# A change to a kernel

A Trainium2 kernel in raw Bass for eight cores. Each change is traced through the code before it is run; then its result is given, and at the end why.

## The inputs

From the reference program:

~~~python
D_MODEL = 1024
BATCH = 8
SEQ = 2048
DEPTH = 2
DEC_BATCH = 128
DEC_SEQ = 1
GM_HEADS = 4
GM_HEAD_DIM = D_MODEL // 8
GM_WIDTH = GM_HEADS * GM_HEAD_DIM
GM_CHUNK = 128
ML_HEADS = 4
ML_HEAD_DIM = D_MODEL // 8
ML_WIDTH = ML_HEADS * ML_HEAD_DIM
ML_CONV = 4
ML_CHUNK = 64
D_MIX = GM_WIDTH + ML_WIDTH
N_IN = 2 * GM_WIDTH + 2 * ML_WIDTH + 2 * ML_HEADS
MEM_TOKENS = 256
XA_HEADS = 4
XA_HEAD_DIM = D_MODEL // XA_HEADS
D_FF = 4 * D_MODEL
EPS = 1e-6
NEG = -1e30
def setup_inputs(seed: int = 0) -> dict:
    key = jax.random.key(seed)
    ks = iter(jax.random.split(key, 48))
    f32 = jnp.float32
    nrm = lambda shape, s: s * jax.random.normal(next(ks), shape, f32)
    gain = lambda shape: 1.0 + nrm(shape, 0.02)
    H, Dh = ML_HEADS, ML_HEAD_DIM
    return {
        "x_prompt": nrm((BATCH, SEQ, D_MODEL), 1.0),
        "x_sample": nrm((DEC_BATCH, DEC_SEQ, D_MODEL), 1.0),
        "mem_prompt": nrm((BATCH, MEM_TOKENS, D_MODEL), 1.0),
        "cache_mem_k": nrm((DEPTH, DEC_BATCH, MEM_TOKENS, XA_HEADS, XA_HEAD_DIM), 1.0),
        "cache_mem_v": nrm((DEPTH, DEC_BATCH, MEM_TOKENS, XA_HEADS, XA_HEAD_DIM), 1.0),
        "state_C": nrm((DEPTH, DEC_BATCH, H, Dh, Dh), 0.1),
        "state_n": nrm((DEPTH, DEC_BATCH, H, Dh), 0.1),
        "state_m": 2.0 + nrm((DEPTH, DEC_BATCH, H), 0.5),
        "state_conv": nrm((DEPTH, DEC_BATCH, ML_CONV - 1, ML_WIDTH), 1.0),
        "norm_mix_g": gain((DEPTH, D_MODEL)),
        "w_in": nrm((DEPTH, D_MODEL, N_IN), D_MODEL ** -0.5),
        "gm_v_norm_g": gain((DEPTH, GM_WIDTH)),
        "gm_ws": nrm((DEPTH, GM_HEADS, GM_CHUNK, GM_CHUNK), GM_CHUNK ** -0.5),
        "gm_bs": 1.0 + nrm((DEPTH, GM_HEADS, GM_CHUNK), 0.1),
        "ml_conv_w": nrm((DEPTH, ML_CONV, ML_WIDTH), 0.5),
        "ml_conv_b": nrm((DEPTH, ML_WIDTH), 0.01),
        "ml_wq": nrm((DEPTH, H, Dh, Dh), Dh ** -0.5),
        "ml_wk": nrm((DEPTH, H, Dh, Dh), Dh ** -0.5),
        "ml_wv": nrm((DEPTH, H, Dh, Dh), Dh ** -0.5),
        "ml_b_i": nrm((DEPTH, H), 0.1),
        "ml_b_f": jnp.linspace(3.0, 6.0, H, dtype=f32)[None, :] + nrm((DEPTH, H), 0.1),
        "ml_out_norm_g": gain((DEPTH, ML_WIDTH)),
        "ml_skip": 1.0 + nrm((DEPTH, ML_WIDTH), 0.1),
        "w_out": nrm((DEPTH, D_MIX, D_MODEL), D_MIX ** -0.5),
        "norm_mem_g": gain((DEPTH, D_MODEL)),
        "w_ck": nrm((DEPTH, D_MODEL, D_MODEL), D_MODEL ** -0.5),
        "w_cv": nrm((DEPTH, D_MODEL, D_MODEL), D_MODEL ** -0.5),
        "norm_xa_g": gain((DEPTH, D_MODEL)),
        "w_cq": nrm((DEPTH, D_MODEL, D_MODEL), D_MODEL ** -0.5),
        "w_co": nrm((DEPTH, D_MODEL, D_MODEL), D_MODEL ** -0.5),
        "norm_ffn_g": gain((DEPTH, D_MODEL)),
        "w_up": nrm((DEPTH, D_MODEL, D_FF), D_MODEL ** -0.5),
        "w_down": nrm((DEPTH, D_FF, D_MODEL), D_FF ** -0.5),
        "norm_f_g": gain((D_MODEL,)),
    }
~~~

## The kernel

This version passes the check below. Parts that the changes do not touch are left out, as marked.

~~~python
import math
from contextlib import ExitStack
import numpy as np
import concourse.bass as bass
import concourse.mybir as mybir
from concourse.bass_utils import run_bass_kernel_spmd
F32 = mybir.dt.float32
BF16 = mybir.dt.bfloat16
AF = mybir.ActivationFunctionType
ALU = mybir.AluOpType
AX = mybir.AxisListType
NCORES = 8
DEPTH = 2
# ... lines 14 to 23 left out
GT = 2
# ... lines 25 to 27 left out
IN_SPECS = [
# ... lines 29 to 39 left out
    ("norm_ffn_g", [DEPTH, D]), ("w_up", [DEPTH, D, DFF]), ("w_down", [DEPTH, DFF, D]),
# ... lines 41 to 72 left out
class Steps:
# ... lines 74 to 80 left out
    def inc(self, ins, l, name):
        self.done += 1
        assert self.done == self.at(l, name), name
        ins.then_inc(self.sem, 1)
def v4(ap, n=128):
    return ap.rearrange("p (h x) -> p h x", h=4)
def bc4(ap, r, n=128):
    return ap.unsqueeze(2).to_broadcast([r, 4, n])
def build_nc():
    nc = bass.Bass("TRN2", target_bir_lowering=False)
    I = {n: nc.dram_tensor(n, s, F32, kind="ExternalInput").ap() for n, s in IN_SPECS}
    O = {n: nc.dram_tensor(n, s, F32, kind="ExternalOutput").ap() for n, s in OUT_SPECS}
    with ExitStack() as top:
        def sem(name):
            return top.enter_context(nc.semaphore(name))
        base = 16640
        end = 229344
        place = [base]
        def sb(name, shape, dt, where=place):
            nbytes = int(np.prod(shape[1:])) * mybir.dt.size(dt)
            t = nc.alloc_sbuf_tensor_at(name, shape, dt, offset=where[0])
            where[0] += (nbytes + 31) // 32 * 32
            assert where[0] <= end, (name, where[0])
            return t
        xP = sb("xP", [128, NT, D], F32)
        xS = sb("xS", [NS, D], F32)
        identf = sb("identf", [128, 128], F32)
        identb = sb("identb", [128, 128], BF16)
        maskst = sb("maskst", [128, 128], F32)
        onesf = sb("onesf", [128, 128], F32)
        onesb = sb("onesb", [1, 128], BF16)
        selb = sb("selb", [128, 16, 16], F32)
        gbc = sb("gbc", [128, D], F32)
        hn = sb("hn", [128, 2, D], BF16)
        nst = sb("nst", [128, 8, 2], F32)
# ... lines 116 to 122 stand in the diff
        wv = sb("wv", [128, 4, 128], BF16, pl)
        kvo_at = [pl[0]]
        gvbc = sb("gvbc", [128, 512], F32, pl)
        pcol = sb("pcol", [128, 28], F32, pl)
        bif = sb("bif", [4, 4], F32, pl)
# ... lines 128 to 134 stand in the diff
        hT = sb("hT", [128, 3, 8, GW], BF16, pl)
        uT_at = pl[0]
        uT = sb("uT", [128, 4, GW], BF16, pl)
        vtok = sb("vtok", [128, GT, 512], BF16, pl)
        vg = sb("vg", [128, 2, 512], F32, pl)
        cacc_at = pl[0]
        cacc = sb("cacc", [128, 4, GW], F32, pl)
        kvo_at.append(pl[0])
        tht = sb("tht", [128, 4, GW], BF16, pl)
        xmb_at = pl[0]
        xmb = sb("xmb", [128, 4, GW], BF16, pl)
        par_at = []
        caT, sigo, qT, kT, Ktok = [], [], [], [], []
        for p in range(2):
            par_at.append(pl[0])
            caT.append(sb("caT%d" % p, [128, 4, GW], BF16, pl))
            sigo.append(sb("sigo%d" % p, [128, 4, GW], BF16, pl))
            qT.append(sb("qT%d" % p, [128, 4, GW], BF16, pl))
            kT.append(sb("kT%d" % p, [128, 4, GW], BF16, pl))
            Ktok.append(sb("Ktok%d" % p, [128, GT, 512], BF16, pl))
# ... lines 155 to 160 stand in the diff
        ST = sb("ST", [128, 4, 128], BF16, pl)
        mend = sb("mend", [3, 512], F32, [hct_at])
        nend = sb("nend", [4, 128], F32, [hct_at + 2048])
        Cst = sb("Cst", [128, 2, 2, 129], F32, pl)
        Cbf = sb("Cbf", [128, 2, 2, 129], BF16, pl)
        Em = sb("E", [128, 2, 4, 8], F32, pl)
        small = sb("small", [128, 2, 8, 2, 2], F32, pl)
        vst = sb("vst", [128, GT, 2], F32, pl)
        emf = sb("emf", [128, 2, 2], F32, pl)
        nflat = sb("nflat", [128, 2, 2], F32, pl)
        Gd = sb("Gd", [4, 4, GT], F32, pl)
        mc = sb("mc", [4, 1], F32, pl)
# ... lines 173 to 180 stand in the diff
        hTs = sb("hTs", [128, 8, 32], BF16, pl)
        uvs = sb("uvs", [128, 2, 128], F32, pl)
        xms = sb("xms", [128, 128], F32, pl)
        os_ = sb("os", [128, 128], F32, pl)
        zg = sb("zg", [128, 2], F32, pl)
        gs = sb("gs", [128, 24], F32, pl)
        zj = sb("zj", [128, 128], F32, pl)
        assert pl[0] <= uT_at
        pl = [uT_at]
        memt = sb("memt", [128, 2, D], F32, pl)
        assert pl[0] <= cacc_at
        pl = [cacc_at]
        rb = sb("rb", [128, 8, 128], F32, pl)
        assert pl[0] <= xmb_at
        pl = [xmb_at]
        cs = sb("cs", [128, 3, 128], F32, pl)
        n0 = sb("n0", [128, 128], F32, pl)
        assert pl[0] <= par_at[0]
        mnT = sb("mnT", [128, 8, MEM], BF16, [hT_at])
        pl = [keep]
        Wck = sb("Wck", [128, 8, D], BF16, pl)
        Wcv = sb("Wcv", [128, 8, D], BF16, pl)
        assert pl[0] <= hT_at
        C0a = sb("C0a", [128, 2, 2, 4, 128], F32, [par_at[0]])
        kvo = [sb("kvo%d" % i, [128, 512], F32, [a]) for i, a in enumerate(kvo_at)]
        C0b = sb("C0b", [128, 2, 2, 4, 128], F32, [uT_at])
        C0t = [C0a[:, 0], C0a[:, 1], C0b[:, 0], C0b[:, 1]]
        qmask = sb("qmask", [128, 4, R, R], F32, [hT_at + 8 * GW * 2])
        pl = [par_at[0] + 8192]
        mask32 = sb("mask32", [128, 32], F32, pl)
        hsum = sb("hsum", [128, 128], F32, pl)
        m0 = sb("m0", [128, 1], F32, pl)
        par = sb("par", [128, 5], F32, pl)
        prod = sb("prod", [128, 4, 128], F32, pl)
        s1 = sb("s1", [128, 128], F32, pl)
        th = sb("th", [128, 128], F32, pl)
        ca0 = sb("ca0", [128, 128], F32, pl)
        cask = sb("cask", [128, 128], F32, pl)
        cxb = sb("cxb", [128, 2, 128], BF16, pl)
        cxT = sb("cxT", [128, 2, 128], BF16, pl)
        qvk = sb("qvk", [128, 3, 128], F32, pl)
        wv_s = sb("wv_s", [128, 128], F32, pl)
        kk = sb("kk", [128, 128], F32, pl)
        vn = sb("vn", [128, 128], F32, pl)
        dg = sb("dg", [128, 128], F32, pl)
        decbc = sb("decbc", [128, 128], F32, pl)
        wvm = sb("wvm", [128, 4, 128], F32, pl)
# ... lines 228 to 239 stand in the diff
        sqf = sb("sqf", [128, 2, D], BF16, [mvT_at])
        mkT = sb("mkT", [128, 8, MEM], BF16, [hT_at])
# ... lines 242 to 248 stand in the diff
        pT = sb("pT", [128, 2, R, 4], F32, pl)
        att_s = sb("att_s", [128, 256], BF16, pl)
        attTs = sb("attTs", [128, 8, R], BF16, pl)
# ... lines 252 to 258 stand in the diff
        qb = sb("qb", [128, 2, D], F32, pl)
        Pm = sb("Pm", [128, 2, 4, R, R], F32, pq)
        Pun = sb("Pun", [128, 2, 2, MEM], F32, pl)
        Pn = sb("Pn", [128, 2, 4, MEM], BF16, pl)
        PTs = sb("PTs", [128, 2, 8, 128], BF16, pl)
        hq_s = sb("hq_s", [R, D], F32, pl)
        scT = sb("scT", [128, 2, R, 4], F32, pl)
        nsta_at = pl[0]
        nsta = sb("nsta", [128, 33, 2], F32, pl)
        assert pl[0] <= early_at
        hqd = nc.dram_tensor("hqd", [DEPTH, R, D], F32, kind="Internal").ap()
        pl = [arena]
# ... lines 271 to 280 stand in the diff
        PSB = PS[:, 3:5, :].rearrange("p a (b x) -> p a b x", b=2)
        PSC = PS[:, 5:7, :].rearrange("p a (b x) -> p a b x", b=2)
        PH = PS[:, 3, :].bitcast(BF16).rearrange("p (a h x) -> p a h x", a=2, h=4)[:, 0]
        s_bar = sem("stage_end")
        s_const = sem("constants_set")
        s_constv = sem("identb_set")
        s_x = [sem("x_loaded%d" % i) for i in range(NG)]
        s_xs = sem("xs_loaded")
        s_gbc = sem("gain_loaded")
        s_ss = sem("norm_sumsq")
        s_r0 = sem("norm_mean")
        s_rs = sem("norm_rstd")
        s_hn = sem("norm_scaled")
        s_hnT = sem("norm_transposed")
        s_hT = sem("norm_copied_out")
        s_win = {c: sem("win_loaded_%s" % c) for c in "gxuvo"}
        s_wsm = sem("wqkv_loaded")
        s_wout = sem("wout_loaded")
        s_mixc = sem("mixer_rows_loaded")
        s_prep = sem("mixer_prep_pe")
        s_prepv = sem("mixer_prep_dve")
        s_prepp = sem("mixer_prep_pool")
        s_rfull = sem("ring_filled")
        s_rf = [sem("ring_emptied%d" % i) for i in range(2)]
        s_vss = sem("v_sumsq")
        s_vr0 = sem("v_mean")
        s_vrs = sem("v_rstd")
        s_vtok = sem("v_normed")
        s_halo = sem("conv_halo_kept")
        s_xmb = sem("xm_bf16")
        s_sk = sem("skip_scaled")
        s_cv = sem("conv_tap")
        s_th = sem("conv_tanh")
# ... lines 314 to 384 left out
        s_ffull = sem("ffn_ring_filled")
        s_ff = [sem("ffn_ring_emptied%d" % i) for i in range(6)]
        s_aT = sem("ffn_squared")
        s_yo = sem("y_scaled")
        s_yst = [sem("y_stored%d" % i) for i in range(2)]
        N_MIX, N_MIXS, N_MEM, N_ATTS, N_ATT, N_FFN, N_PER = 0, 16, 17, 19, 20, 36, 53
# ... lines 391 to 397 left out
        for it in range(18):
            if it + 4 < 16:
                SQ.append(it + 4)
            if it >= 3:
                SQ.append(16 + it - 3)
# ... lines 403 to 423 left out
        def pool_rstd(e, n, rows):
            ns = nslot(n, rows)
            e.wait_ge(s_ss, sq_at(n) + 1)
            e.tensor_scalar(out=ns[:, 1:2], in0=ns[:, 0:1], scalar1=1.0 / D, scalar2=EPS,
                            op0=ALU.mult, op1=ALU.add).then_inc(s_r0, 1)
            e.wait_ge(s_r0, sq_at(n) + 1)
            e.tensor_tensor(out=ns[:, 1:2], in0=ns[:, 1:2], in1=mhalf[0:rows, 0:1],
                            op=ALU.pow).then_inc(s_rs, 1)
# ... lines 432 to 465 left out
        def pe_mixN(e, l, g, j, halves=(0, 1)):
            pe_transpose(e, l * N_PER + N_MIX + GT * g + j, 128, halves)
        def pe_mixA(e, l, g):
# ... lines 469 to 477 left out
            e.wait_ge(s_hT, 2 * (l * N_PER + N_MIX + GT * g + GT))
# ... lines 479 to 507 left out
            for c in range(2):
# ... lines 509 to 517 left out
                if g + 1 < NG:
                    pe_mixN(e, l, g + 1, 0, (c,))
# ... lines 520 to 526 left out
            for c in range(2):
# ... lines 528 to 542 left out
                if g + 1 < NG:
                    pe_mixN(e, l, g + 1, 1, (c,))
# ... lines 545 to 650 left out
        def act_mixN(e, l, g, j, halves=(0, 1)):
            n = l * N_PER + N_MIX + GT * g + j
            act_copy_out(e, n, hT[:, g % 3, :, j * 128:(j + 1) * 128], 128, halves)
        def act_mixsq(e, l, g, j):
            if l == 0:
                e.wait_ge(s_x[g], 16)
            act_sumsq(e, l * N_PER + N_MIX + GT * g + j, xP[:, GT * g + j, :], 128)
        def act_mixA(e, l, g):
# ... lines 659 to 684 left out
            for c in range(2):
# ... lines 686 to 688 left out
                if g + 1 < NG:
                    act_mixsq(e, l, g + 1, c)
# ... lines 691 to 772 left out
        def dve_prep(e, l):
            e.wait_ge(s_gbc, 16 * (4 * l + 1))
# ... lines 775 to 780 left out
        def dve_mixN(e, l, g, j):
            dve_scale(e, l * N_PER + N_MIX + GT * g + j, xP[:, GT * g + j, :], 128)
        def dve_mixA(e, l, g):
# ... lines 784 to 819 left out
            for j in range(GT):
                if g + 1 < NG:
                    dve_mixN(e, l, g + 1, j)
# ... lines 823 to 914 left out
                e.scalar_tensor_tensor(out=hT[:, g % 3, 4:8, sl], in0=sigo[p][:, :, sl], scalar=1.0, in1=hT[:, g % 3, 4:8, sl],
                                       op0=ALU.add, op1=ALU.mult).then_inc(s_y, 1)
                yield
            for j in range(GT):
                for hf in range(2):
                    e.wait_ge(s_op, 4 * G + 2 * j + hf + 1)
                    xv = xP[:, GT * g + j, hf * 512:(hf + 1) * 512]
                    e.tensor_tensor(out=xv, in0=PS[:, 5 + hf, :], in1=xv, op=ALU.add).then_inc(s_xa, 1)
                    yield
        def dve_mix_end(e, l):
            e.wait_ge(s_cst, NT * (l + 1))
            e.tensor_tensor(out=Gd[:, :, 0], in0=G3[:, GW - 1:GW].to_broadcast([4, 4]), in1=identf[0:4, 0:4],
                            op=ALU.mult).then_inc(s_mendv, 1)
            e.wait_ge(s_mends, 3 * l + 2)
            e.tensor_tensor(out=Ctmp[:], in0=Cst[:], in1=emf[:].unsqueeze(3).to_broadcast([128, 2, 2, 129]),
                            op=ALU.mult).then_inc(s_mendv, 1)
            e.wait_ge(s_mendv, 3 * l + 2)
            e.tensor_copy(out=nflat[:], in_=Ctmp[:, :, :, 128]).then_inc(s_mendv, 1)
        def pool_const(e):
            e.memset(identf[:], 0.0).then_inc(s_const, 1)
            e.wait_ge(s_const, 1)
            e.affine_select(out=identf[:], in_=identf[:], pattern=[[-1, 128]], compare_op=ALU.not_equal, fill=1.0, base=0,
                            channel_multiplier=1).then_inc(s_const, 1)
            e.memset(onesf[:], 1.0).then_inc(s_const, 1)
            e.memset(onesb[:], 1.0).then_inc(s_const, 1)
            e.wait_ge(s_const, 3)
            e.affine_select(out=maskst[:], in_=onesf[:], pattern=[[1, 128]], compare_op=ALU.is_ge, fill=0.0, base=0,
                            channel_multiplier=-1).then_inc(s_const, 1)
            e.affine_select(out=selb[:], in_=onesf[:, 0:16].unsqueeze(1).to_broadcast([128, 16, 16]),
                            pattern=[[1, 16], [-1, 16]], compare_op=ALU.is_equal, fill=0.0, base=0,
                            channel_multiplier=0).then_inc(s_const, 1)
            e.memset(mhalf[:], -0.5).then_inc(s_const, 1)
            e.affine_select(out=sel4[:].rearrange("p (a b) -> p a b", a=4), in_=onesf[0:4, :].rearrange("p (a b) -> p a b", a=4),
# ... lines 948 to 954 stand in the diff
            win("g", 2048, 2056)
            win("x", 1024, 1536)
            win("u", 0, 512)
            win("v", 512, 1024)
            win("o", 1536, 2048)
            e.dma_start(out=wq[:], in_=I["ml_wq"][l].rearrange("h d e -> d h e")).then_inc(s_wsm, 16)
            e.dma_start(out=wk[:], in_=I["ml_wk"][l].rearrange("h d e -> d h e")).then_inc(s_wsm, 16)
            e.dma_start(out=wv[:], in_=I["ml_wv"][l].rearrange("h d e -> d h e")).then_inc(s_wsm, 16)
            e.dma_start(out=bsr[:], in_=I["gm_bs"][l].rearrange("(o h) t -> o h t", o=1)).then_inc(s_wsm, 16)
            e.dma_start(out=Wout[:], in_=I["w_out"][l].rearrange("(k p) n -> p k n", p=128)).then_inc(s_wout, 16)
# ... lines 965 to 970 stand in the diff
            G = l * NG + g
            if g == NG - 1:
                e.wait_ge(s_op, 4 * (G - 1))
                SPOOL.inc(e.memset(hTs[:], 0.0), l, "hz")
            if g == 0:
                e.memset(xmT[:, :, 0:3], 0.0).then_inc(s_halo, 1)
            else:
                e.wait_ge(s_cv, 12 * G)
                e.tensor_copy(out=xmT[:, :, 0:3], in_=xmT[:, :, GW:GW + 3]).then_inc(s_halo, 1)
            yield
            yield
            yield
            b, k, _ = ring(G, RX + 1)
            e.wait_ge(s_rf[b], k + 1)
            e.tensor_copy(out=xmb[:, :, :], in_=xmT[:, :, 3:GW + 3]).then_inc(s_xmb, 1)
            yield
            for j in range(GT):
                if g + 1 < NG:
                    pool_rstd(e, l * N_PER + N_MIX + GT * (g + 1) + j, 128)
                elif j == 0:
                    pool_rstd(e, l * N_PER + N_MIXS, R)
                yield
            for j in range(GT):
                e.wait_ge(s_vss, GT * G + j + 1)
                e.tensor_scalar(out=vst[:, j, 1:2], in0=vst[:, j, 0:1], scalar1=1.0 / 512, scalar2=EPS, op0=ALU.mult,
                                op1=ALU.add).then_inc(s_vr0, 1)
                e.wait_ge(s_vr0, GT * G + j + 1)
                e.tensor_tensor(out=vst[:, j, 1:2], in0=vst[:, j, 1:2], in1=mhalf[:, 0:1], op=ALU.pow).then_inc(s_vrs, 1)
                yield
            for r in range(6):
                if g == NG - 1 and r == 3:
                    pool_ckv(e, l)
# ... lines 1003 to 1031 left out
        def sp_rows(e, l):
            def row(out, in_, **kw):
                e.dma_start(out=out, in_=in_, **kw).then_inc(s_mixc, 16)
            row(pstage[0:16, :], I["ml_conv_w"][l].rearrange("j (c p) -> (j c) p", p=128))
            row(pstage[16:20, :], I["ml_conv_b"][l].rearrange("(c p) -> c p", p=128))
            row(pstage[20:24, :], I["ml_skip"][l].rearrange("(c p) -> c p", p=128))
            row(pstage[24:28, :], I["ml_out_norm_g"][l].rearrange("(c p) -> c p", p=128))
            row(wsm[:], I["gm_ws"][l].rearrange("h t s -> t h s"))
            row(bif[:, 0:1], I["ml_b_i"][l].rearrange("(p o) -> p o", o=1))
            row(bif[:, 1:2], I["ml_b_f"][l].rearrange("(p o) -> p o", o=1))
            row(bif[:, 2:3], I["gm_ws"][l][:, 0, 0:1], allow_slow_non_contiguous=True)
            row(bif[:, 3:4], I["gm_bs"][l][:, 0:1], allow_slow_non_contiguous=True)
            row(gvbc[:], I["gm_v_norm_g"][l].partition_broadcast(128))
# ... lines 1045 to 1084 left out
        def pool_ckv(e, l):
            e.wait_ge(s_rfull, ring_z(l, 1)[2])
            for w, name, s_w in ((Wck, "w_ck", s_wck), (Wcv, "w_cv", s_wcv)):
                e.dma_start(out=w[:], in_=I[name][l].rearrange("(k p) n -> p k n", p=128)).then_inc(s_w, 16)
# ... lines 1089 to 1175 left out
        def dve_smp(e, l):
# ... lines 1177 to 1302 left out
            e.wait_ge(s_gbc, 16 * (4 * l + 3))
# ... lines 1304 to 1307 left out
        def pool_smp(e, l):
            e.wait_ge(s_mst, 64 * (l + 1))
            e.dma_start(out=Wcq[:], in_=I["w_cq"][l].rearrange("(k p) n -> p k n", p=128)).then_inc(s_wcq, 16)
# ... lines 1311 to 1316 left out
            e.dma_start(out=Wco[:], in_=I["w_co"][l].rearrange("(k p) n -> p k n", p=128)).then_inc(s_wco, 16)
            for t in range(4):
                pool_rstd(e, l * N_PER + N_ATT + t, 128)
# ... lines 1320 to 1324 left out
            pool_rstd(e, l * N_PER + N_ATTS, R)
# ... lines 1326 to 1332 left out
        def c_load(e, l, i):
            e.dma_start(out=C0t[i % 4], in_=I["sC"][l, 2 * i:2 * i + 2].rearrange("s h k v -> k s h v")).then_inc(s_c0[i % 4], 16)
        def sp_smp_rows(e, l):
# ... lines 1336 to 1339 left out
            e.dma_start(out=gbc[:], in_=I["norm_mem_g"][l].partition_broadcast(128)).then_inc(s_gbc, 16)
            b, k, _ = ring(G, RM + 1)
            e.wait_ge(s_rf[b], k + 1)
            e.dma_start(out=memt[:], in_=I["mem"].rearrange("(t p) d -> p t d", p=128)).then_inc(s_mem, 16)
            e.wait_ge(s_ca, 2 * (G + 1))
            for h in range(4):
                sl = slice(128 * h, 128 * h + 128)
                row(rb[32 * h:32 * h + 32, 0:4, :], I["ml_conv_w"][l][:, sl].partition_broadcast(32))
                for j, n in ((4, "ml_skip"), (5, "ml_out_norm_g"), (6, "gm_v_norm_g"), (7, "ml_conv_b")):
                    row(rb[32 * h:32 * h + 32, j, :], I[n][l][sl].partition_broadcast(32))
            e.wait_ge(s_szero, 3 * (l + 1))
            for h in range(4):
                sl = slice(128 * h, 128 * h + 128)
                row(cs[32 * h:32 * h + R, :, :], I["scv"][l][:, :, sl])
                row(n0[32 * h:32 * h + R, :], I["sn"][l][:, sl])
                row(m0[32 * h:32 * h + R, :], I["sm"][l][:, h:h + 1], allow_slow_non_contiguous=True)
            c_load(e, l, 0)
            c_load(e, l, 1)
        def sp_smp(e, l):
# ... lines 1359 to 1362 left out
            e.dma_start(out=gbc[:], in_=I["norm_xa_g"][l].partition_broadcast(128)).then_inc(s_gbc, 16)
            out(O["cv_s"][l][:, 0:2, :], I["scv"][l][:, 1:3, :])
# ... lines 1365 to 1398 left out
        def dve_memn(e, l):
            e.wait_ge(s_gbc, 16 * (4 * l + 2))
# ... lines 1401 to 1403 left out
        def pool_memn(e, l):
            for mt in range(2):
                pool_rstd(e, l * N_PER + N_MEM + mt, 128)
# ... lines 1407 to 1712 left out
        def dve_att(e, l):
# ... lines 1714 to 1739 left out
            for t in range(18):
# ... lines 1741 to 1755 left out
                else:
                    for hf in range(2):
                        if t == 17:
                            if hf == 0:
                                e.wait_ge(s_gbc, 16 * (4 * l + 4))
# ... lines 1761 to 1805 left out
        def pool_att(e, l):
            APOOL.inc(e.memset(att_s[:], 0.0), l, "attz")
            for t in SQ[4:-1]:
                pool_rstd(e, l * N_PER + N_ATT + t, 128 if t < 32 else R)
# ... lines 1810 to 1813 left out
        def kv_load(e, l, t):
            q = 2 * R * l + t
            e.dma_start(out=KV[:, q % 3], in_=I["ck" if t < R else "cv"][l, t % R].rearrange("(t p) d -> p t d", p=128)).then_inc(
                s_kv[q % 3], 16)
        def sp_att(e, l):
# ... lines 1819 to 1833 left out
            e.dma_start(out=gbc[:], in_=I["norm_ffn_g"][l].partition_broadcast(128)).then_inc(s_gbc, 16)
        FB = ((0, 416), (416, 832), (832, 1248), (1248, 1664), (1664, NP + R))
        FUP, FDN = 20, 34
# ... lines 1837 to 1840 left out
        def up_index(l, c):
            return 4 * (2 * FUP + FDN) * l + (2 * FUP + FDN) * (c // 2) + FUP * (c % 2)
# ... lines 1843 to 1863 left out
                             func=AF.Copy).then_inc(s_hT, 1)
        def pe_ffn(e, l):
            n = l * N_PER + N_FFN
            def fill(i):
                if i >= 6:
                    e.wait_ge(s_ff[i % 6], i // 6)
                return PS[:, i % 6, :]
            for j in range(1, 4):
                pe_ffn_turn(e, l, j)
            for fq in range(4):
                for ch in range(2):
                    c = 2 * fq + ch
                    i = up_index(l, c)
                    e.wait_ge(s_wup[c % 3], slot_value(l, c))
                    for b, (t0, t1) in enumerate(FB):
                        if c == 0:
                            e.wait_ge(s_hT, 2 * (n + min(NT + 1, (t1 + 127) // 128)))
                        for fc in range(4):
                            ps = fill(i)
                            for kk in range(8):
                                ins = e.matmul(ps[:, 0:t1 - t0], lhsT=Wup[:, c % 3, kk, fc * 128:(fc + 1) * 128],
                                               rhs=hfT[:, kk, t0:t1], start=kk == 0, stop=kk == 7)
                            ins.then_inc(s_ffull, 1)
                            i += 1
                            j = 4 + 4 * b + fc
                            if c == 0 and j <= NT:
                                pe_ffn_turn(e, l, j)
                for ch in range(2):
                    e.wait_ge(s_wdn[(2 * fq + ch) % 3], slot_value(l, 2 * fq + ch))
                e.wait_ge(s_aT, 160 * l + 40 * (fq + 1))
                for j in range(NT + 1):
                    rows = ffn_rows(j)
                    for hf in range(2):
# ... lines 1897 to 1903 stand in the diff
        def act_ffn(e, l):
            n = l * N_PER + N_FFN
            q = 160 * l
            for j in range(4):
                act_ffn_copy(e, l, j)
            act_sumsq(e, n + 15, xP[:, 15, :], 128)
            e.wait_ge(s_ss, sq_at(n + 15) + 1)
            for c in range(8):
                i = up_index(l, c)
                for b, (t0, t1) in enumerate(FB):
                    for fc in range(4):
                        if q >= 2:
                            e.wait_ge(s_aT, q - 1)
                        e.wait_ge(s_ffull, i + 1)
                        e.activation(out=rl[:, q % 2, 0:t1 - t0], in_=PS[:, i % 6, 0:t1 - t0],
                                     func=AF.Relu).then_inc(s_ff[i % 6], 1)
                        i += 1
                        q += 1
                        j = 4 + 4 * b + fc
                        if c == 0 and j <= NT:
                            act_ffn_copy(e, l, j)
        def add_index(l, fq, j):
            return up_index(l, 2 * fq) + 2 * FUP + 2 * j + 1
        def act_final(e, t):
            n = DEPTH * N_PER + t
            rows = ffn_rows(t)
            i = add_index(DEPTH - 1, 3, t)
            e.wait_ge(s_ff[i % 6], i // 6 + 1)
            if t >= 2:
                e.wait_ge(s_yo, t - 1)
            e.activation(out=hn[0:rows, n % 2, :], in_=ffn_x(t), func=AF.Square,
                         accum_out=nst[0:rows, n % 8, 0:1]).then_inc(s_ss, 1)
        def dve_ffn_scale(e, l, j):
            n = l * N_PER + N_FFN
            e.wait_ge(s_hnT, 2 * (n + j - 1))
            dve_scale(e, n + j, ffn_x(j), ffn_rows(j))
        def dve_ffn(e, l):
            for j in range(2, NT + 1):
                dve_ffn_scale(e, l, j)
            for fq in range(4):
                i = up_index(l, 2 * fq) + 2 * FUP
                for j in range(NT + 1):
                    for hf in range(2):
                        xv = ffn_x(j)[:, hf * 512:(hf + 1) * 512]
                        e.wait_ge(s_ffull, i + 1)
                        e.tensor_tensor(out=xv, in0=PS[0:ffn_rows(j), i % 6, :], in1=xv, op=ALU.add).then_inc(s_ff[i % 6], 1)
# ... lines 1950 to 1955 stand in the diff
            n = DEPTH * N_PER + t
            rows = ffn_rows(t)
            if t == 0:
                e.wait_ge(s_gbc, 16 * (4 * DEPTH + 1))
            e.wait_ge(s_rs, n + 1)
            if t >= 2:
                e.wait_ge(s_yst[t % 2], 16 * (t // 2))
            e.scalar_tensor_tensor(out=yo[0:rows, t % 2, :], in0=ffn_x(t), scalar=nst[0:rows, n % 8, 1:2], in1=gbc[0:rows, :],
                                   op0=ALU.mult, op1=ALU.mult).then_inc(s_yo, 1)
        def load_up(e, l, c):
            e.dma_start(out=Wup[:, c % 3], in_=I["w_up"][l][:, c * 512:(c + 1) * 512].rearrange(
                "(k p) n -> p k n", p=128)).then_inc(s_wup[c % 3], 16)
# ... lines 1968 to 1974 stand in the diff
            for c in range(3):
                load_dn(c)
            q = 160 * l
            for c in range(8):
                i = up_index(l, c)
                if c > 0:
                    e.wait_ge(s_ffull, i)
                    if c % 2 == 1 and c + 2 < 8:
                        load_up(e, l, c + 2)
                    if c % 2 == 0:
                        if c + 2 < 8:
                            load_up(e, l, c + 2)
                        load_dn(c + 1)
                        if c + 2 < 8:
                            load_dn(c + 2)
                for b, (t0, t1) in enumerate(FB):
                    for fc in range(4):
                        e.wait_ge(s_ff[i % 6], i // 6 + 1)
                        e.tensor_tensor(out=aT[:, 4 * (c % 2) + fc, t0:t1], in0=rl[:, q % 2, 0:t1 - t0],
# ... lines 1994 to 1999 stand in the diff
            e.wait_ge(s_constv, 1)
# ... lines 2001 to 2007 stand in the diff
                    if g + 1 < NG:
                        merge(pe_mixB(e, l, g), 12, pe_mixA(e, l, g + 1), 22)
                    else:
                        merge(pe_mixB(e, l, g), 12, pe_memn(e, l), 2)
                pe_mix_end(e, l)
                nb += 1
                barrier(e, nb)
                lead("abbbaaa", pe_smp(e, l), NSMP, pe_memkv(e, l), NMK)
                nb += 1
                barrier(e, nb)
                merge(pe_att(e, l), NATT, pe_atts(e, l), NATS)
                pe_ffn_turn(e, l, 0)
                nb += 1
# ... lines 2021 to 2032 stand in the diff
                e.wait_ge(s_prepv, 2 * (l + 1))
                for _ in act_mixA(e, l, 0):
                    pass
                for g in range(NG):
                    if g + 1 < NG:
                        merge(act_mixB(e, l, g), 12, act_mixA(e, l, g + 1), 22)
                    else:
                        merge(act_mixB(e, l, g), 12, act_memn(e, l), 2)
                act_mix_end(e, l)
                nb += 1
                barrier(e, nb)
                lead("abbbaaa", act_smp(e, l), NSMP, act_memkv(e, l), NMK)
                nb += 1
                barrier(e, nb)
                merge(act_att(e, l), NATT, act_atts(e, l), NATS)
                act_att_end(e, l)
                nb += 1
# ... lines 2050 to 2055 stand in the diff
                act_final(e, t)
        def dve_program(e):
            nb = 0
            e.wait_ge(s_const, 8)
# ... lines 2060 to 2066 stand in the diff
                for g in range(NG):
                    if g + 1 < NG:
                        merge(dve_mixB(e, l, g), 12, dve_mixA(e, l, g + 1), 22)
                    else:
                        merge(dve_mixB(e, l, g), 12, dve_memn(e, l), 2)
                dve_mix_end(e, l)
                nb += 1
                barrier(e, nb)
                lead("aaabbba", dve_smp(e, l), NSMP, dve_memkv(e, l), NMK)
                nb += 1
                barrier(e, nb)
                merge(dve_att(e, l), NATT, dve_atts(e, l), NATS)
                nb += 1
                barrier(e, nb)
                dve_ffn(e, l)
                if l + 1 < DEPTH:
                    nb += 1
                    barrier(e, nb)
        def pool_program(e):
            nb = 0
# ... lines 2087 to 2093 stand in the diff
                for g in range(NG):
                    if g + 1 < NG:
                        merge(pool_mixB(e, l, g), 12, pool_mixA(e, l, g + 1), 22)
                    else:
                        merge(pool_mixB(e, l, g), 12, pool_memn(e, l), 2)
                pool_smp_rows(e, l)
                nb += 1
                barrier(e, nb)
                pool_smp(e, l)
                nb += 1
                barrier(e, nb)
                pool_att(e, l)
                nb += 1
                barrier(e, nb)
                pool_ffn(e, l)
                if l + 1 < DEPTH:
                    nb += 1
                    barrier(e, nb)
            for t in range(NT + 1):
                pool_rstd(e, DEPTH * N_PER + t, 128 if t < NT else R)
        def sp_program(e):
            nb = 0
            e.dma_start(out=gbc[:], in_=I["norm_mix_g"][0].partition_broadcast(128)).then_inc(s_gbc, 16)
            for l in range(DEPTH):
                if l == 0:
                    for g in range(NG):
                        if g == 2:
                            e.wait_ge(s_win["u"], 16)
                        e.dma_start(out=xP[:, GT * g:GT * g + GT, :],
                                    in_=I["xp"][GW * g:GW * (g + 1), :].rearrange("(t p) d -> p t d", p=128)).then_inc(s_x[g], 16)
# ... lines 2124 to 2131 stand in the diff
                barrier(e, nb)
                sp_smp(e, l)
                nb += 1
                barrier(e, nb)
                sp_att(e, l)
                nb += 1
                barrier(e, nb)
                e.wait_ge(s_hn, (l + 1) * N_PER)
# ... lines 2140 to 2145 stand in the diff
                rows = 128 if t < NT else R
                e.wait_ge(s_yo, t + 1)
                e.dma_start(out=O["y_p"][t * 128:(t + 1) * 128, :] if t < NT else O["y_s"],
                            in_=yo[0:rows, t % 2, :]).then_inc(s_yst[t % 2], 16)
            e.wait_ge(s_yst[0], 16 * 9)
            e.wait_ge(s_yst[1], 16 * 8)
        with nc.Block() as block:
            @block.tensor
            def _(e):
                pe_program(e)
            @block.scalar
            def _(e):
                act_program(e)
            @block.vector
            def _(e):
                dve_program(e)
            @block.gpsimd
            def _(e):
                pool_program(e)
            @block.sync
            def _(e):
                sp_program(e)
    return nc
_NC_CACHE = {}
def kernel(**inputs):
    f32 = lambda a: np.ascontiguousarray(np.asarray(a, dtype=np.float32))
    inp = {k: f32(v) for k, v in inputs.items()}
    if "nc" not in _NC_CACHE:
        _NC_CACHE["nc"] = build_nc()
    nc = _NC_CACHE["nc"]
    wnames = [n for n, _ in IN_SPECS[9:]]
    in_maps = []
    for cid in range(NCORES):
# ... lines 2179 to 2192 left out
        in_maps.append({k: np.ascontiguousarray(v) for k, v in m.items()})
# ... lines 2194 to 2212 left out
~~~

## The check

Each version is built for the chip and then run in the instruction-level simulator with its race detector on. The run must end, and the outputs must be finite and agree with the reference within bounds. A version can fail by a data race, a semaphore race, a deadlock, NaN or inf, wrong values, a read of memory that it has not written, or a refusal by the build. The simulator fills memory that was never written with NaN and refuses most reads of bytes that still belong to an earlier tile.

## Change 1, to the kernel above

~~~diff
--- before.py
+++ after.py
@@ -116,7 +116,8 @@
         sel4 = sb("sel4", [4, 128], F32)
         mhalf = sb("mhalf", [128, 4], F32)
         arena = place[0]
-        pl = [arena]
+        blk = end - 23712
+        pl = [blk]
         Wout = sb("Wout", [128, 8, D], BF16, pl)
         wq = sb("wq", [128, 4, 128], BF16, pl)
         wk = sb("wk", [128, 4, 128], BF16, pl)
@@ -128,7 +129,8 @@
         kvo_at.append(pl[0])
         WsT = sb("WsT", [128, 4, 128], BF16, pl)
         bsr = sb("bsr", [1, 4, 128], BF16, pl)
-        keep = pl[0]
+        assert pl[0] == end
+        keep = arena
         pl = [keep]
         Win = sb("Win", [128, 8, NIN], BF16, pl)
         hT_at = pl[0]
@@ -155,6 +157,7 @@
         rest_at = pl[0]
         cV = sb("cV", [128, 2, GT, 2, 2, 129], BF16, pl)
         xmT = sb("xmT", [128, 4, GW + 3], F32, pl)
+        cask_at = pl[0]
         caskip = sb("caskip", [128, 4, GW], F32, pl)
         hct_at = pl[0]
         hct = sb("hct", [128, 2, 512], BF16, pl)
@@ -173,8 +176,8 @@
         out_at = pl[0]
         Gm = sb("G", [4, 4, GW], F32, pl)
         Ctmp = sb("Ctmp", [128, 2, 2, 129], F32, pl)
-        mixer_end = pl[0]
-        pa = [cacc_at]
+        assert pl[0] <= blk
+        pa = [cask_at]
         wsm = sb("wsm", [128, 4, 128], F32, pa)
         pstage = sb("pstage", [28, 128], F32, pa)
         pl = [hT_at + 2 * 8 * GW * 2]
@@ -228,12 +231,14 @@
         ymix = sb("ymix", [128, 2, 128], BF16, pl)
         ymixTs = sb("ymixTs", [128, 8, R], BF16, pl)
         sample_end = pl[0]
-        early_at = end - 16384 - 2 * 4096
+        early_at = blk - 16384 - 2 * 4096
+        assert early_at <= cask_at
         pl = [early_at]
         Wcq = sb("Wcq", [128, 8, D], BF16, pl)
         mvT_at = pl[0]
         mkb = sb("mkb", [128, 2, D], BF16, pl)
         mvb = sb("mvb", [128, 2, D], BF16, pl)
+        assert pl[0] == blk
         assert sample_end <= early_at
         mvT = sb("mvT", [128, 8, MEM], BF16, [mvT_at])
         sqj = sb("sqj", [128, D], BF16, [mvT_at + 4096])
@@ -242,7 +247,7 @@
         WqT = sb("WqT", [128, 2, D], BF16, [mvT_at + 4096])
         Aw = sb("Aw", [128, 8, D], BF16, [keep])
         Wco = sb("Wco", [128, 8, D], BF16, [keep + 16384])
-        pl = [arena]
+        pl = [blk]
         Bw = sb("Bw", [128, 8, D], BF16, pl)
         hxTs = sb("hxTs", [128, 8, R], BF16, pl)
         hxT = sb("hxT", [128, 2, 8, 128], BF16, pl)
@@ -252,7 +257,6 @@
         p_sb = sb("p_sb", [64, MEM], F32, pl)
         sst = sb("sst", [64, 4], F32, pl)
         sms = sb("sms", [128, 4, 3, 2], F32, pl)
-        assert pl[0] <= keep
         pl = [hT_at]
         KV = sb("KV", [128, 3, 2, D], F32, pl)
         pq = [pl[0]]
@@ -271,10 +275,12 @@
         hfT = sb("hfT", [128, 8, NP + R], BF16, pl)
         aT = sb("aT", [128, 8, NP + R], BF16, pl)
         Wup = sb("Wup", [128, 3, 8, 512], BF16, [early_at])
-        Wdn = sb("Wdn", [128, 3, 4, 1024], BF16, pl)
+        Wdn = [sb("Wdn%d" % i, [128, 4, 1024], BF16, pl) for i in range(2)]
+        assert pl[0] <= nsta_at
+        pl = [blk]
+        Wdn.append(sb("Wdn2", [128, 4, 1024], BF16, pl))
         rl = sb("rl", [128, 2, 512], F32, pl)
         yo = sb("yo", [128, 2, D], F32, pl)
-        assert pl[0] <= nsta_at
         PS = top.enter_context(nc.psum_tensor("PS", [128, 8, 512], F32))
         PT = PS[:, 7, :].bitcast(BF16).rearrange("p (a b x) -> p a b x", a=2, b=4)
         PF = [PS[:, 7 - i, :].bitcast(BF16)[:, 0:512].rearrange("p (b x) -> p b x", b=4) for i in range(2)]
@@ -948,7 +954,7 @@
                             pattern=[[1, 4], [0, 32]], compare_op=ALU.is_equal, fill=0.0, base=0,
                             channel_multiplier=-1).then_inc(s_const, 1)
             e.wait_ge(s_const, 8)
-        def pool_prep(e, l):
+        def pool_mix_loads(e, l):
             def win(c, c0, c1):
                 e.dma_start(out=Win[:, :, c0:c1], in_=I["w_in"][l][:, c0:c1].rearrange("(k p) n -> p k n", p=128)).then_inc(
                     s_win[c], 16)
@@ -965,6 +971,9 @@
             e.wait_ge(s_mixc, 160 * (l + 1))
             e.affine_select(out=wsm[:], in_=wsm[:], pattern=[[0, 4], [-1, 128]], compare_op=ALU.is_ge, fill=0.0, base=0,
                             channel_multiplier=1).then_inc(s_prepp, 1)
+        def pool_prep(e, l):
+            if l == 0:
+                pool_mix_loads(e, l)
             e.memset(Cst[:], 0.0).then_inc(s_cset, 1)
             e.memset(Cbf[:], 0.0).then_inc(s_cset, 1)
         def pool_mixA(e, l, g):
@@ -1897,7 +1906,7 @@
                         ps = fill(i)
                         for fc in range(8):
                             ins = e.matmul(ps[0:rows, :], lhsT=aT[:, fc, j * 128:j * 128 + rows],
-                                           rhs=Wdn[:, (2 * fq + fc // 4) % 3, fc % 4, hf * 512:(hf + 1) * 512],
+                                           rhs=Wdn[(2 * fq + fc // 4) % 3][:, fc % 4, hf * 512:(hf + 1) * 512],
                                            start=fc == 0, stop=fc == 7)
                         ins.then_inc(s_ffull, 1)
                         i += 1
@@ -1950,6 +1959,9 @@
                         i += 1
                     if l == DEPTH - 1 and fq == 3 and j > 0:
                         dve_final(e, j - 1)
+                    if l + 1 < DEPTH and fq == 3 and j in (6, 8):
+                        e.wait_ge(s_gbc, 16 * (4 * (l + 1) + 1))
+                        dve_mixN(e, l + 1, 0, (j - 6) // 2)
             if l == DEPTH - 1:
                 dve_final(e, NT)
         def dve_final(e, t):
@@ -1968,7 +1980,7 @@
         def pool_ffn(e, l):
             n = l * N_PER + N_FFN
             def load_dn(c):
-                e.dma_start(out=Wdn[:, c % 3], in_=I["w_down"][l][c * 512:(c + 1) * 512, :].rearrange(
+                e.dma_start(out=Wdn[c % 3][:], in_=I["w_down"][l][c * 512:(c + 1) * 512, :].rearrange(
                     "(k p) n -> p k n", p=128)).then_inc(s_wdn[c % 3], 16)
             load_up(e, l, 2)
             pool_rstd(e, n + 15, 128)
@@ -1994,6 +2006,12 @@
                                         in1=rl[:, q % 2, 0:t1 - t0], op=ALU.mult).then_inc(s_aT, 1)
                         i += 1
                         q += 1
+            if l + 1 < DEPTH:
+                e.wait_ge(s_ffull, up_index(l, 7) + FUP)
+                e.wait_ge(s_aT, 160 * (l + 1))
+                pool_mix_loads(e, l + 1)
+                for j in range(GT):
+                    pool_rstd(e, (l + 1) * N_PER + N_MIX + j, 128)
         def pe_program(e):
             nb = 0
             e.wait_ge(s_const, 8)
@@ -2001,7 +2019,7 @@
             for l in range(DEPTH):
                 pe_prep(e, l)
                 for j in range(GT):
-                    pe_mixN(e, l, 0, j)
+                    pe_mixN(e, l, 0, j, (0, 1) if l == 0 or j > 0 else (1,))
                 for _ in pe_mixA(e, l, 0):
                     pass
                 for g in range(NG):
@@ -2021,12 +2039,13 @@
                 barrier(e, nb)
                 pe_ffn(e, l)
                 if l + 1 < DEPTH:
+                    pe_mixN(e, l + 1, 0, 0, (0,))
                     nb += 1
                     barrier(e, nb)
         def act_program(e):
             nb = 0
             for l in range(DEPTH):
-                for j in range(GT):
+                for j in range(GT if l == 0 else 0):
                     act_mixsq(e, l, 0, j)
                 for j in range(GT):
                     act_mixN(e, l, 0, j)
@@ -2050,6 +2069,10 @@
                 barrier(e, nb)
                 act_ffn(e, l)
                 if l + 1 < DEPTH:
+                    for j in range(GT):
+                        i = add_index(l, 3, j)
+                        e.wait_ge(s_ff[i % 6], i // 6 + 1)
+                        act_mixsq(e, l + 1, 0, j)
                     nb += 1
                     barrier(e, nb)
             for t in range(NT + 1):
@@ -2060,7 +2083,7 @@
             e.tensor_copy(out=identb[:], in_=identf[:]).then_inc(s_constv, 1)
             for l in range(DEPTH):
                 dve_prep(e, l)
-                for j in range(GT):
+                for j in range(GT if l == 0 else 0):
                     dve_mixN(e, l, 0, j)
                 for _ in dve_mixA(e, l, 0):
                     pass
@@ -2087,7 +2110,7 @@
             pool_const(e)
             for l in range(DEPTH):
                 pool_prep(e, l)
-                for j in range(GT):
+                for j in range(GT if l == 0 else 0):
                     pool_rstd(e, l * N_PER + N_MIX + j, 128)
                 for _ in pool_mixA(e, l, 0):
                     pass
@@ -2124,8 +2147,6 @@
                         if g == 0:
                             sp_rows(e, l)
                     e.dma_start(out=xS[:], in_=I["xs"]).then_inc(s_xs, 16)
-                else:
-                    sp_rows(e, l)
                 sp_smp_rows(e, l)
                 sp_mix_end(e, l)
                 nb += 1
@@ -2140,6 +2161,9 @@
                 gain = I["norm_mix_g"][l + 1] if l + 1 < DEPTH else I["norm_f_g"]
                 e.dma_start(out=gbc[:], in_=gain.partition_broadcast(128)).then_inc(s_gbc, 16)
                 if l + 1 < DEPTH:
+                    e.wait_ge(s_ffull, up_index(l, 7) + FUP)
+                    e.wait_ge(s_aT, 160 * (l + 1))
+                    sp_rows(e, l + 1)
                     nb += 1
                     barrier(e, nb)
             for t in range(NT + 1):
~~~

### Trace

1. The hunks in order.
- SBUF: `blk = end - 23712` takes Wout to bsr; `keep = arena`.
- `cask_at` is recorded; wsm and pstage move there from `cacc_at`.
- `early_at = blk - 24576`, moving Wcq, mkb, mvb and Wup.
- Bw and its neighbours move to `blk`.
- Wdn becomes three tensors: two after aT, the third at `blk`, followed by rl and yo.
- `pool_prep` splits; `pool_mix_loads` holds the weight DMAs and the wsm select.
- PE and Pool index the Wdn list.
- DVE runs two `dve_mixN` calls for layer l+1 at fq 3, j = 6 and 8, behind s_gbc.
- Pool ends the FFN with the next loads and two `pool_rstd`.
- PE transposes half 0 of the next tile 0 before the barrier.
- ACT runs two `act_mixsq` before the barrier.
- SP issues `sp_rows(l + 1)` before the barrier; the old calls at layer 1 go.

2. The weight block. Wout 16384, wq/wk/wv 3072, gvbc 2048, pcol 128 padded, bif 32, WsT 1024, bsr 1024 total 23712, so `assert pl[0] == end` holds. With base 16640, xP 65536, xS 4096, identf 512, identb 256, maskst 512, onesf 512, onesb 256, selb 1024, gbc 4096, hn 4096, nst 64, sel4 512 and mhalf 32, arena is 98144. blk is 205632, a multiple of 32.

3. The mixer. Win is 8*2056*2 = 32896, so hT_at = 131040. hT 12288 gives uT_at 143328. uT, vtok and vg end at cacc_at 151520; cacc 4096, tht 2048 and xmb 2048 reach par_at[0] = 159712. Two parities of 10240 reach rest_at 180192. cV 4128 gives 184320; xmT 4144 padded to 4160 gives cask_at 188480. caskip and hct reach 194624, ST 195648, Cst 197728, Cbf 198784, Em and small 199296, the five small rows 199456, G 200480, Ctmp 202560. That is under 205632. early_at = 181056 is under cask_at, and 24576 bytes on is exactly blk. The mixer and sample tensors all shifted by 23712 together, early_at included, so their mutual aliases are the former ones.

4. FFN space. hfT is 33024: 98144 to 131168. aT ends at 164192. Wdn0 and Wdn1 end at 180576. nsta_at: KV from 131040 ends 155616, qb 163808, Pun 167904, Pn 172000, PTs 176096, hq_s 180192, scT 180704. 180576 <= 180704 holds, and nsta ends 180992 <= 181056. At blk, Wdn2 8192, rl 4096 and yo 8192 end at 226112 < 229344. Bw's list was bounded by the same 23712 bytes, and `sb` now tests it against `end`. All space asserts that can be formed close.

5. Does the early load of Wout overwrite a Wdn2 still being read? Wout covers 205632 to 222016: Wdn2, rl and part of yo. In fq 3 PE reads slots (6+0)%3 = 0 and 7%3 = 1. Slot 2 was last read in fq 2 (chunk 5). Pool waits `s_ffull` at up_index(0,7)+FUP = 222+20+20 = 262; PE issued fq 2's downs, indices up to 221, before. The Trainium skill states that matmuls start and complete in program order, so the increment at 262 covers them.

6. rl and yo. rl's last reader is Pool's square; `e.wait_ge(s_aT, 160 * (l + 1))` waits for all 8*20 squares of layer 0, and ACT's writes precede them through s_ff. yo is written only by `dve_final` in layer 1, while the early load runs only for `l + 1 < DEPTH`. Closed.

7. Win lands on 98144 to 131040, inside hfT and 128 bytes short of aT at 131168. hfT is read only by the up matmuls, all counted in 262. aT, still read by fq 3, is not touched. wsm and pstage at 188480 to 191040 lie in Wup slots 0 and 1 (181056 to 197440), last read by chunks 6 and 7, also counted. gvbc and bif lie in the blk region beyond rl. SP holds the same two waits before its rows. Closed.

8. caskip over wsm: could caskip be written before PE has read wsm? It follows the convolution, which needs pcol, and ACT holds `s_prepv` at 2*(l+1). The exact writer is in left-out lines, but the skip follows the prep by its data.

9. Semaphore counts. `sp_rows` issues ten rows, 160 per layer, matching `s_mixc` at 320 for layer 1. s_gbc: one at start plus four per layer; the load after FFN 0 is the fifth, 16*5 = 80, which is what DVE awaits at 16*(4*1+1). SP issues it after s_hn reaches 53, reached by n = 52 at the beginning of `dve_ffn`. s_gbc's next load comes from SP in `sp_smp_rows`, later.

10. Is there a cycle at fq 3, j = 6? DVE waits there for n = 53's mean chain: ACT `act_mixsq` waits s_ff at add_index(0,3,0) = 222+40+1 = 263, DVE's second add of tile 0, done before j = 6; tile 1's is 265, also before. Pool first passes `pool_mix_loads`, which needs SP's rows; SP needs only 262 and s_aT 160, reached without any fq 3 add. Pool then runs `pool_rstd` for 53 and 54. DVE at j = 8 needs 54. PE may stall on its six slots meanwhile, but no party to the chain waits on those fills. It closes.

11. Same-engine hazards. The Trainium skill warns that a same-engine read after write on VectorE is not safe by itself. xP tile 0 is added by DVE and read by `dve_mixN`. The chain add, s_ff, ACT sum of squares, s_ss, Pool, s_rs, DVE scale orders it, provided `dve_scale` waits s_rs as `dve_final` does in `e.wait_ge(s_rs, n + 1)`; its body is left out.

12. hn and nst. n = 53 uses hn slot 1, formerly 51; n = 54 slot 0, formerly 52. PE's turns for these happen during c = 0 (j <= 16), far before the s_ffull values DVE and ACT have transitively passed. nst slots 5 and 6 held 13 and 14, scaled before any fq 3 add. The scratch output of `act_sumsq` is in left-out lines; if it is hn, as in `act_final`, it is covered by the same order.

13. PE half 0. `pe_mixN(e, l + 1, 0, 0, (0,))` writes PT, bank 7. FFN fills use `i % 6`, banks 0 to 5; turns use banks 7 and 6 and were copied out in c = 0. It waits for DVE's n = 53, given at j = 6. After the barrier PE does half 1, and tile 1 whole, so each half is transposed once and the s_hnT count stays two per tile. ACT's copy into hT (131040, over aT) is after the barrier. `pe_prep` now runs between halves; its banks are left out, so a clash with bank 7 cannot be tested.

14. Removed calls at layer 1: `act_mixsq`, `dve_mixN`, `pool_rstd` and `sp_rows` are each replaced exactly once, in the same order on each engine. `pool_prep` still clears Cst and Cbf after the barrier, so those memsets do not meet Wup.

15. Forecast. No fault is established. The riskiest new access is the layer 1 load of Wout over Wdn2 and rl while the last down projection runs; `e.wait_ge(s_ffull, up_index(l, 7) + FUP)` with the s_aT wait closes it. The remaining doubt is bank 7 across the unseen `pe_prep` and the scratch of `act_sumsq`. A pass is expected.

Verdict before the run: it passes the check (chance of passing: 80 in 100).

### Result

The version passed the check. It also gave the right result on a Trainium2 chip.

## Why change 1 passed

A near version failed with a data race:

~~~text
RaceCondition: Single-core race (core 0)
WRITE(Wout_56) without proper synchronization with prior op READ(rl_177) which is Pool instruction #447, but this WRITE is only synchronized with Pool instructions through #446. The current op is SDMA packets on SWDGE queue 0 (qPoolDynamic) engines 0,1,2,3,4,5,6,7,8,9,10,11,12,13,14,15 (#39 on engine 0).
Prior Instruction I-23043 :  PL TensorTensor out=[dt.bfloat16@aT_172_set+14048:[[16512, 128], [1, 400]]] in=[dt.float32@rl_177_set:[[1024, 128], [1, 400]], dt.float32@rl_177_set:[[1024, 128], [1, 400]]] op=AluOpType.mult  update:S[ffn_squared]++1
[cut]
~~~

From that version to this one:

~~~diff
--- before.py
+++ after.py
@@ -2009,4 +2009,5 @@
             if l + 1 < DEPTH:
                 e.wait_ge(s_ffull, up_index(l, 7) + FUP)
+                e.wait_ge(s_aT, 160 * (l + 1))
                 pool_mix_loads(e, l + 1)
                 for j in range(GT):
~~~

The riskiest new access is the early `Wout` load. `Wout` takes bytes 205632 to 222016, over `Wdn2` (to 213824), all of `rl` (to 217920) and part of `yo`. For `Wdn2`, `e.wait_ge(s_ffull, up_index(l, 7) + FUP)` suffices: 262 counts every fill through the last up matmul, after the last read of slot 2.

That count does not reach Pool's own last reads of `rl`. `e.wait_ge(s_aT, 160 * (l + 1))` waits for all 160 squares. The near version lacks only this line, and its message names the pair: `WRITE(Wout_56)` against `READ(rl_177)`, the Pool multiply #447. Its output offset 14048 = 6*2064 + 1664 with length 400 is an odd chunk, `fc` 2, last block; only chunk 7 among these lies beyond what Pool holds proof of, so q = 158, `rl` half 0.

Pool holds proof only through #446. For q = 159 it waits for ACT's relu, and ACT had waited `s_aT` at q - 1 = 158, which covers squares 0 to 157.

The deciding rule comes from the message: issuing the DMA from Pool's queue after the multiply does not count as synchronization. The Trainium skill likewise says that a Pool instruction's completion gates what waits on its semaphore. The passing run and the chip run agree; no chip run of the near version is shown.

The trace in hindsight. Step 6 decided it, citing the very `s_aT` wait that the near version lacks; step 5 closed `Wdn2`. Step 3 is false: "G 200480, Ctmp 202560". `Gm` is 4*256*4 = 4096 bytes per partition, so it ends at 203552, and `Ctmp` (2080 padded) at 205632. That equals `blk`, so `assert pl[0] <= blk` holds with no byte spare. The step's last sentence is also too wide: `wsm` and `pstage` leave `cacc_at` for `cask_at` and now lie under `caskip`, and `kvo[0]` and `kvo[1]` move up with the weight block.

Steps 8, 11, 12 and 13 rested in part on left-out lines: the writer of `caskip`, `dve_scale`, the scratch of `act_sumsq`, and the banks of `pe_prep`. The pass settles these for the simulator's run; the chip run shows only a right result.

To carry over. When a load is moved ahead of a barrier onto bytes that an earlier stage reads, list every tensor under those bytes and check a completion wait for each reader, including compute on the queue that issues the DMA.
